# A change to a kernel

A Trainium2 kernel in raw Bass. Each change is traced through the code before it is run; then its result is given, and at the end why.

## The inputs

From the reference program:

~~~python
D_MODEL = 1024
BATCH = 1
SEQ = 256
DEPTH = 2
N_HEADS = 16
HEAD_DIM = D_MODEL // N_HEADS
D_FF = ((8 * D_MODEL // 3 + 127) // 128) * 128
CONV_WIDTH = 3
CHUNK = 64
Q_BLOCK = 128
N_A_LAYERS = DEPTH // 2
N_B_LAYERS = DEPTH - N_A_LAYERS
RMS_EPS = 1e-6
FORGET_BIAS = 3.0
N_MIXERS = 2
N_ATTN_LAYERS = (DEPTH + 1) // 2
N_REC_LAYERS = DEPTH // 2
HEAD_DIM_2 = 64
N_HEADS_2 = D_MODEL // HEAD_DIM_2
N_KV_HEADS = 2
GROUP = N_HEADS_2 // N_KV_HEADS
ATTN_WIDTH = N_HEADS_2 * HEAD_DIM_2
KV_WIDTH = N_KV_HEADS * HEAD_DIM_2
ATTN_IN = 2 * ATTN_WIDTH + 2 * KV_WIDTH
WINDOW = 128
ATTN_BLOCK = 128
ROPE_THETA = 500000.0
ROPE_DIM = HEAD_DIM_2 // 4
REC_HEADS = 8
REC_KEY_DIM = 128
REC_VALUE_DIM = D_MODEL // REC_HEADS
FORGET_DIM = REC_HEADS * REC_KEY_DIM
REC_WIDTH = REC_HEADS * REC_VALUE_DIM
REC_IN = 2 * FORGET_DIM + 2 * REC_WIDTH
REC_CHUNK = 32
NORM_EPS = 1e-6
_drawn_inputs = setup_inputs
def setup_inputs(seed=0):
    out = dict(first_inputs(seed))
    for name, value in second_inputs(seed + 1).items():
        if name != "x":
            out[name + "_2"] = value
    return out
def setup_inputs(seed=0):
    import zlib
    import numpy as np
    out = dict(_drawn_inputs(seed))
    spreads = {}
    factors = {'pre_norm_w_2': 3.141,
     'post_norm_w_2': 4.831,
     'attn_sinks_2': 5.254,
     'rec_lb_logits_2': 2.802,
     'rec_gnorm_w_2': 27.207,
     'attn_b_out_2': 8.0}
    for name, (base, spread) in spreads.items():
        noise = np.random.default_rng([zlib.crc32(name.encode()), seed]).standard_normal(out[name].shape)
        drawn = base * np.exp(spread * noise) if base else spread * noise
        out[name] = __import__('jax').numpy.asarray(drawn.astype(out[name].dtype))
    for name, factor in factors.items():
        out[name] = (out[name] * factor).astype(out[name].dtype)
    return out
~~~

## The kernel

This version passes the check below. Parts that the changes do not touch are left out, as marked.

~~~python
from contextlib import ExitStack
import numpy as np
import concourse.bass as bass
from concourse import mybir
F32 = mybir.dt.float32
F32R = mybir.dt.float32r
BF16 = mybir.dt.bfloat16
I32 = mybir.dt.int32
I8 = mybir.dt.int8
ALU = mybir.AluOpType
ACT = mybir.ActivationFunctionType
AX = mybir.AxisListType
P = 128
D = 1024
T = 256
# ... lines 16 to 21 stand in the diff
KVW = 128
REC_H = 8
EPS = 1e-6
# ... lines 25 to 30 left out
HL = 3
# ... lines 32 to 38 left out
U0, E0 = {}, {}
# ... lines 40 to 42 left out
    U0[_name], E0[_name] = _u, len(V_FREED)
# ... lines 44 to 52 left out
PV = {}
# ... lines 54 to 59 left out
def build(nc, stream, pvec, post_g, x_in, wf, bf, b_in, b_out, sinks, gnorm, pos, out):
    with ExitStack() as ctx:
        def sb(name, shape, dt=F32):
            return ctx.enter_context(nc.sbuf_tensor(name, shape, dt))
        def sem(name):
            return ctx.enter_context(nc.semaphore(name))
# ... lines 66 to 68 left out
        xT_hi = sb("xT_hi", [P, KT, T], F32R)
        xT_lo = sb("xT_lo", [P, KT, T], F32R)
        oT_hi = sb("oT_hi", [P, KT, T], F32R)
        oT_lo = sb("oT_lo", [P, KT, T], F32R)
        h = sb("h", [P, TT, D])
        hn = sb("hn", [P, TT, D])
        qT = sb("qT", [P, KT, T])
        kT = sb("kT", [P, KT, T])
        vt = sb("vt", [P, TT, D])
        gbc = sb("gbc", [P, D])
        pv = sb("pv", [P, NPV])
        arena = sb("arena", [P, 11264])
        ident = sb("ident", [P, P])
# ... lines 82 to 93 stand in the diff
        sink_bc = sb("sink_bc", [P, H])
        gn_bc = sb("gn_bc", [P, P])
        pos_i = sb("pos_i", [P, TT], I32)
        pos_f = sb("pos_f", [P, TT])
# ... lines 98 to 104 stand in the diff
        esink = sb("esink", [P, H, 2])
        rsum = sb("rsum", [P, 2, H, 2])
        lbv = sb("lbv", [P, 5, KT])
        rst = sb("rst", [P, 6, TT * REC_H])
        psC = ctx.enter_context(nc.psum_tensor("psC", [P, 4, 512], F32))
        psD = ctx.enter_context(nc.psum_tensor("psD", [P, 4, 512], F32))
        psD_rows = psD[:, :, :].rearrange("p (t b) n -> p t (b n)", t=TT)
# ... lines 112 to 114 left out
        unit_done = sem("unit_done")
        chunk_freed_v = sem("chunk_freed_v")
        chunk_freed_s = sem("chunk_freed_s")
        x_loaded = [sem(f"x_loaded{i}") for i in range(TT)]
        pv_loaded = sem("pv_loaded")
        small_loaded = sem("small_loaded")
        gbc_loaded = sem("gbc_loaded")
# ... lines 122 to 132 stand in the diff
        scale_spread = sem("scale_spread")
        scale_copied = sem("scale_copied")
        raw_kept = sem("raw_kept")
        rows_done = sem("rows_done")
        xT_turned = sem("xT_turned")
        xT_hi_done = sem("xT_hi_done")
# ... lines 139 to 145 stand in the diff
        rope = {n: sem(f"rope_{n}") for n in ("arg", "sin", "z", "silu", "applied", "q_turned", "q_copied", "k_turned", "k_copied")}
        ffn = [{n: sem(f"ffn{i}_{n}") for n in ("scaled", "centre", "tap1", "gate", "up", "gelu", "g", "g_hi", "g_lo")} for i in range(2)]
        rec = {n: sem(f"rec_{n}") for n in ("v1", "s1", "silu", "ready", "kdiff", "qdiff", "kexp", "qexp", "kx", "qx", "level", "cross", "crossed",
                                            "picked", "o", "osq", "oss", "oguess", "gated", "turned", "ohi", "olo")}
        stored = sem("stored")
        block = ctx.enter_context(nc.Block())
        def region(at, n):
            return arena[:, at:at + n]
        st_abs = [region(384 * i, 384) for i in range(2)]
        st_exp = [region(768 + 384 * i, 384) for i in range(2)]
        st_keep = [region(1536 + 384 * i, 384) for i in range(3)]
# ... lines 157 to 165 stand in the diff
        xs = region(3584, 1024).rearrange("p (g a t) -> p g a t", g=2, a=2)
        qk_tok = region(2304, 2304).rearrange("p (t w) -> p t w", t=TT)
        kdup = region(4608, 512).rearrange("p (t g r d) -> p t g r d", t=TT, g=2, r=2)
        rtmp = region(5120, 1152).rearrange("p (i n d) -> p i n d", i=4, d=ROPE_HALF)
        bin_bc = region(6272, 1280)
        bout_bc = region(7552, 1024)
        ysb = region(8576, 2048).rearrange("p (t n) -> p t n", t=TT)
        gated_t = region(10624, 512).rearrange("p (b n) -> p b n", b=2)
        cum = region(0, 2048)
# ... lines 175 to 179 left out
        hn_T = hn[:, :, :].rearrange("p t (k n) -> p (t k) n", n=T)
# ... lines 181 to 185 left out
        def bank(e, b):
            return psC[:, 2 * (e % 2) + b, :]
        def unit_hi(u):
# ... lines 189 to 194 stand in the diff
            return ap.rearrange("p (b two m) -> p b two m", two=2, m=m)
# ... lines 196 to 200 left out
        def _(sp):
# ... lines 202 to 209 left out
            with sp.Fori(1, whole) as i:
                for s in range(RAW):
# ... lines 212 to 227 stand in the diff
            fills = [(ident_b, 0.0), (neg_tri, -1.0), (neg_ones, -1.0), (mask_stick, 0.0),
                     (mask_causal, 0.0), (mask_window, 0.0)]
            for t, value in fills:
# ... lines 231 to 237 stand in the diff
                nc.gpsimd.memset(half, 1).then_inc(pool_step, 1)
                done += 1
            pool.wait_ge(pool_step, done)
            def keep(view, op, fill, base, pattern, mult):
                return nc.gpsimd.affine_select(out=view, in_=view, compare_op=op, fill=fill, base=base,
                                               pattern=pattern, channel_multiplier=mult)
            keep(ident_b[:, :], ALU.not_equal, 1.0, 0, [[-1, P]], 1).then_inc(consts_pool, 1)
            keep(mask_level[:, 0, :], ALU.not_equal, 1.0, 0, [[-1, P]], 1).then_inc(consts_pool, 1)
            keep(neg_tri[:, :], ALU.is_ge, 0.0, 0, [[-1, P]], 1).then_inc(consts_pool, 1)
            for a in (0, 256):
                keep(mask_stick[:, a:a + P], ALU.is_gt, NEG, 0, [[1, P]], -1).then_inc(consts_pool, 1)
# ... lines 249 to 255 stand in the diff
                done += 1
            pool.wait_ge(pool_step, done)
            for li, m in enumerate(LEVELS[:7]):
# ... lines 259 to 265 stand in the diff
            pool.dma_start(bin_bc, b_in.partition_broadcast(P)).then_inc(bias_loaded, 16)
            pool.dma_start(bout_bc, b_out.partition_broadcast(P)).then_inc(bias_loaded, 16)
# ... lines 268 to 282 left out
        def _(act):
            steps = [0]
            def settle(ins):
                ins.then_inc(act_step, 1)
                steps[0] += 1
                act.wait_ge(act_step, steps[0])
            nsplit = [0]
            def split_hi(u, slot, raw_slot, loads, peeled):
                act.wait_ge(raw_loaded[raw_slot], 16 * loads)
                if not peeled or u >= HL:
                    act.wait_ge(unit_done, u - HL + 1)
                nc.scalar.activation(w_hi[:, slot, :], raw[:, raw_slot, :], ACT.Copy).then_inc(hi_done, 1)
            def split_to(n):
# ... lines 296 to 330 stand in the diff
                chunk_wait(name, c)
                act.wait_ge(row_scale, TT * n + 2)
                nc.scalar.activation(dst, bank(E0[name] + c, 1), ACT.Copy, scale=st[:, 2 * n, 4, 1:2]).then_inc(chunk_freed_s, 1)
# ... lines 334 to 399 left out
            def softmax_attn(w):
                s = sm[w]
                for i in range(H + 5):
# ... lines 403 to 418 left out
                    if i >= 5 and (i - 4) % 2 and (i - 5) // 2 * 2 + 1 < H:
# ... lines 420 to 423 left out
                        else:
                            act.wait_ge(s["out"], 2 * p + 2)
                            src = psC[:, p % 2, 0:T]
# ... lines 427 to 430 left out
            exp_and_ln()
# ... lines 432 to 438 stand in the diff
            split_to(U0["sb_v"] + 2)
# ... lines 440 to 443 left out
            stick()
# ... lines 445 to 456 stand in the diff
            split_to(U0["fox_v"] + 2)
            act.wait_ge(forget["bias"], 1)
            settle(nc.scalar.activation(ftmp[:, 1, :], ftmp[:, 1, :], ACT.Exp, scale=-1.0))
# ... lines 460 to 464 left out
            softmax_attn(0)
# ... lines 466 to 476 stand in the diff
                nc.scalar.activation(zT[:, k, :], zT[:, k, :], ACT.Silu, bias=col("bz", k)).then_inc(rope["silu"], 1)
            exp_and_ln()
            split_to(U0["at_o"] + 3)
            softmax_attn(1)
# ... lines 481 to 486 stand in the diff
            nc.scalar.activation(lbv[:, 1, :], lbv[:, 1, :], ACT.Ln, bias=1.0).then_inc(rec["s1"], 1)
# ... lines 488 to 541 left out
        def _(dve):
            steps = [0]
            def settle(ins):
                ins.then_inc(dve_step, 1)
                steps[0] += 1
                dve.wait_ge(dve_step, steps[0])
# ... lines 548 to 551 left out
            def split_lo(u, slot, raw_slot):
                dve.wait_ge(hi_done, u + 1)
                V.tensor_tensor(w_lo[:, slot, :], raw[:, raw_slot, :], w_hi[:, slot, :].bitcast(F32),
                                ALU.subtract).then_inc(lo_done, 1)
            def split_to(n):
# ... lines 557 to 570 stand in the diff
                    for k in (2 * b, 2 * b + 1):
                        ins = V.scalar_tensor_tensor(xT_lo[:, k, :], psC[:, xbank(n, b), (k % 2) * T:(k % 2) * T + T], col(gain, k),
                                                     xT_hi[:, k, :].bitcast(F32), ALU.mult, ALU.subtract)
# ... lines 574 to 579 stand in the diff
                    dve.wait_ge(ident_made, 1)
                for tt in range(TT):
                    V.tensor_scalar(scale_diag[:, tt * P:tt * P + P], ident[:, :], st[:, 2 * n, 4, tt:tt + 1], None,
                                    ALU.mult).then_inc(diag_made, 1)
            def pre_spread(n):
                dve.wait_ge(scale_spread, n + 1)
                settle(V.tensor_scalar(scale_row[:, :], psD[:, 0, 0:T], -1.0, None, ALU.mult))
            def post(i):
# ... lines 588 to 605 stand in the diff
                chunk_wait(name, c)
                V.tensor_scalar(dst, bank(E0[name] + c, 0), st[:, 2 * n, 4, 0:1], None, ALU.mult).then_inc(chunk_freed_v, 1)
# ... lines 608 to 610 left out
            def evac_features(name, c, dst, scale=None, signal=None, first=0):
                chunk_wait(name, c)
                for b in range(2):
                    k = 4 * (c - first) + 2 * b
                    src, out_ = along(bank(E0[name] + c, b)), dst[:, k:k + 2, :]
# ... lines 616 to 619 left out
                    if signal is not None and b == 0:
                        ins.then_inc(signal, 1)
# ... lines 622 to 628 stand in the diff
                    dve.wait_ge(unit_done, up_done)
# ... lines 630 to 680 left out
            def stick():
                s = sz
                for i in range(H + 5):
# ... lines 684 to 688 left out
                    if 0 <= i - 1 < H:
                        j = i - 1
# ... lines 691 to 698 stand in the diff
                        V.tensor_tensor(oT_lo[:, p, :], psC[:, p % 2, 0:T], oT_hi[:, p, :].bitcast(F32),
                                        ALU.subtract).then_inc(s["olo"], 1)
            def softmax_attn(w):
                s = sm[w]
                for i in range(H + 5):
# ... lines 704 to 721 left out
                    if i >= 5 and (i - 4) % 2 and (i - 5) // 2 * 2 + 1 < H:
                        p = (i - 5) // 2
                        src = psC[:, p % 2, 0:T]
                        if w:
                            dve.wait_ge(s["out"], 2 * p + 2)
                            V.tensor_tensor(gated_t[:, p % 2, :], src, zT[:, p, :], ALU.mult).then_inc(s["gated"], 1)
                            src = gated_t[:, p % 2, :]
                        dve.wait_ge(s["ohi"], p + 1)
                        V.tensor_tensor(oT_lo[:, p, :], src, oT_hi[:, p, :].bitcast(F32), ALU.subtract).then_inc(s["olo"], 1)
            V.memset(ones_row[:, :], 1.0)
# ... lines 732 to 741 stand in the diff
                ins = V.tensor_scalar(ang[:, 0, :, d], pos_f[:, :], float(np.float32(inv_freq[d])), None, ALU.mult)
# ... lines 743 to 772 left out
            split_to(U0["ffn0"] + 2)
# ... lines 774 to 779 stand in the diff
            pre(2, "kv")
            split_to(U0["fox_k"] + 2)
# ... lines 782 to 787 left out
            for k in range(KT):
                dve.wait_ge(xT_hi_done, xt_base(2) + 4 + k + 1)
# ... lines 790 to 807 stand in the diff
            split_to(U0["fox_o"] + 3)
# ... lines 809 to 829 left out
                    ins = V.scalar_tensor_tensor(qk_tok[:, tt, 512 * c:512 * c + 512], bank(E0["at_q"] + c, tt),
                                                 st[:, 8, 4, tt:tt + 1], bin_bc[:, 512 * c:512 * c + 512], ALU.mult, ALU.add)
# ... lines 832 to 907 left out
            for g in range(TT * REC_H):
                ins = V.tensor_tensor_scan(cum[:, P * g:P * g + P], ones_row[:, 0:P], X[0][:, P * g:P * g + P], 0.0,
                                           ALU.mult, ALU.add)
            settle(ins)
# ... lines 912 to 918 stand in the diff
                c4, l4 = level_view(cum, m), level_view(LV, m)
                if li >= 1:
# ... lines 921 to 927 stand in the diff
            def query_side(li):
# ... lines 929 to 967 left out
            for tt in range(TT):
# ... lines 969 to 971 left out
                V.tensor_tensor(X[1][:, rows], psD_rows[:, tt, :], hn[:, tt, :], ALU.mult)
                V.tensor_reduce(rst[:, 0, r], X[0][:, rows].rearrange("p (h v) -> p h v", v=P), AX.X, ALU.add).then_inc(rec["oss"], 1)
# ... lines 974 to 983 stand in the diff
                dve.wait_ge(rec["ohi"], b + 1)
                dst = oT_lo[:, 2 * b:2 * b + 2, :].rearrange("p k t -> p (k t)")
# ... lines 986 to 990 left out
        def _(pe):
            MM = nc.tensor.matmul
            def product3(out, lhs, rhs, start, stop):
                MM(out, lhs[0], rhs[0], start=start, stop=False, skip_group_check=True)
                MM(out, lhs[0], rhs[1], start=False, stop=False, skip_group_check=True)
                return MM(out, lhs[1], rhs[0], start=False, stop=stop, skip_group_check=True)
            def turn(n):
# ... lines 998 to 1005 stand in the diff
# ... lines 1006 to 1009 left out
            def x_wait(n, half):
                pe.wait_ge(xT_lo_done, xt_base(n) + 2 * half + 2)
            def wait_banks(e):
                if e >= 2:
                    pe.wait_ge(chunk_freed_v, V_FREED[e - 2])
                    pe.wait_ge(chunk_freed_s, S_FREED[e - 2])
            def features_half(u, uslot, e, half, xt):
                hi = w_hi[:, uslot, :].rearrange("p (k n) -> p k n", k=4)
                lo = w_lo[:, uslot, :].rearrange("p (k n) -> p k n", k=4)
                pe.wait_ge(lo_done, u + 1)
                for a in range(4):
                    out = psC[:, 2 * (e % 2) + a // 2, (a % 2) * T:(a % 2) * T + T]
                    for k in range(4):
                        kk_ = 4 * half + k
                        ins = product3(out, (hi[:, k, a * P:a * P + P], lo[:, k, a * P:a * P + P]),
                                       (xt[0][:, kk_, :], xt[1][:, kk_, :]), start=(kk_ == 0 and a % 2 == 0),
                                       stop=(kk_ == KT - 1))
                ins.then_inc(unit_done, 1)
            def features(name, n, xt, pre_n=None):
                for c in range(n):
                    e = E0[name] + c
                    wait_banks(e)
                    for half in range(2):
                        u = U0[name] + 2 * c + half
                        if pre_n is not None and c == 0:
                            x_wait(pre_n, half)
                        features_half(u, u % HL, e, half, xt)
                    if pre_n is not None and c == 0:
                        spread_scales(pre_n)
# ... lines 1039 to 1076 left out
            def conv_ffn(layer):
# ... lines 1078 to 1080 left out
                def down(d, u, uslot, par, first, last):
# ... lines 1082 to 1085 left out
                    for tt in range(TT):
                        for c in range(2):
                            for k in range(2):
                                ins = product3(psD[:, 2 * tt + c, :],
# ... lines 1090 to 1097 stand in the diff
                    if j >= 2:
# ... lines 1099 to 1121 left out
                u = u0 + 3 * NJ - 1
# ... lines 1123 to 1128 stand in the diff
                    if i < H:
# ... lines 1130 to 1134 left out
                        MM(z[:, 0:T], kT[p0:p0 + DH, k, 0:P], qT[p0:p0 + DH, k, :], start=False, stop=False, skip_group_check=True)
                        MM(z[:, T:384], kT[p0:p0 + DH, k, P:T], qT[p0:p0 + DH, k, P:T], start=False, stop=False,
# ... lines 1137 to 1147 stand in the diff
                        if j % 2 == 0 and j >= 4:
                            pe.wait_ge(s["olo"], j // 2 - 1)
# ... lines 1150 to 1155 left out
            def softmax_attn(w):
                s = sm[w]
                for i in range(H + 4):
                    if i < H:
                        p0, k = DH * (i % 2), i // 2
                        kk_ = i // 8 if w else k
                        if i >= 2:
                            pe.wait_ge(s["exp"], i - 1)
                        z = psD[:, i % 2, :]
# ... lines 1165 to 1172 stand in the diff
                    if 0 <= i - 2 < H:
# ... lines 1174 to 1192 left out
            pe.wait_ge(sz["olo"], H // 2)
            gather("sb_o", ot)
# ... lines 1195 to 1210 stand in the diff
            pe.wait_ge(chunk_freed_v, V_FREED[E0["fox_q"] + 1])
            pe.wait_ge(chunk_freed_s, S_FREED[E0["fox_q"] + 1])
# ... lines 1213 to 1301 left out
            for tt in range(TT):
                pe.wait_ge(rec["gated"], tt + 1)
                for k in range(KT):
                    at = (k % 2) * T + tt * P
                    nc.tensor.transpose(psC[:, k // 2, at:at + P], X[1][:, tt * D + k * P:tt * D + k * P + P],
                                        ident[:, :]).then_inc(rec["turned"], 1)
            pe.wait_ge(rec["olo"], 4)
            gather("rec_o", ot)
# ... lines 1310 to 1315 stand in the diff
    n = w.shape[1] // 512
    return np.ascontiguousarray(w.reshape(2, 4, P, n, 512).transpose(3, 0, 2, 1, 4)).reshape(2 * n, P, UNIT)
def ffn_units(up, down):
    cols = np.stack([up[:, :FF].reshape(D, NJ, 256), up[:, FF:].reshape(D, NJ, 256)], axis=2)
# ... lines 1320 to 1362 left out
~~~

## The check

Each version is built for the chip and then run in the instruction-level simulator with its race detector on. The run must end, and the outputs must be finite and agree with the reference within bounds. A version can fail by a data race, a semaphore race, a deadlock, NaN or inf, wrong values, a read of memory that it has not written, or a refusal by the build. The simulator fills memory that was never written with NaN and refuses most reads of bytes that still belong to an earlier tile.

## Change 1, to the kernel above

~~~diff
--- before.py
+++ after.py
@@ -16,6 +16,7 @@
 TT = T // P
 KT = D // P
 H = 16
+F2 = 48
 DH = D // H
 FF = 2816
 NJ = FF // 256
@@ -82,12 +83,13 @@
         ident_b = sb("ident_b", [P, P], BF16)
         neg_tri = sb("neg_tri", [P, P])
         neg_ones = sb("neg_ones", [P, P])
+        neg_tri_r = sb("neg_tri_r", [P, P], F32R)
+        neg_ones_r = sb("neg_ones_r", [P, P], F32R)
         mask_stick = sb("mask_stick", [P, 384], BF16)
         mask_causal = sb("mask_causal", [P, 384], BF16)
         mask_window = sb("mask_window", [P, 384], BF16)
         mask_level = sb("mask_level", [P, 8, P], I8)
-        wf_sb = sb("wf_sb", [P, KT, H])
-        bf_sb = sb("bf_sb", [H, 1])
+        bf_sb = sb("bf_sb", [F2, 1])
         ones_row = sb("ones_row", [P, T])
         scale_diag = sb("scale_diag", [P, T])
         scale_row = sb("scale_row", [P, T])
@@ -98,7 +100,7 @@
         ang = sb("ang", [P, 4, TT, ROPE_HALF])
         cosin = sb("cosin", [P, 2, TT, ROPE_HALF])
         eps_t = sb("eps_t", [P, 1])
-        st = sb("st", [P, 12, 6, TT])
+        st = sb("st", [P, 12, 9, TT])
         nmx = sb("nmx", [P, 2, H, 2])
         mx = sb("mx", [P, 2, H, 2])
         sums = sb("sums", [P, 2, H, 2])
@@ -122,11 +124,13 @@
         bias_loaded = sem("bias_loaded")
         ident_made = sem("ident_made")
         consts_pool = sem("consts_pool")
+        consts_act = sem("consts_act")
         consts_dve = sem("consts_dve")
         act_step = sem("act_step")
         dve_step = sem("dve_step")
         pool_step = sem("pool_step")
         norm_ss = sem("norm_ss")
+        norm_half = sem("norm_half")
         norm_guess = sem("norm_guess")
         row_scale = sem("row_scale")
         diag_made = sem("diag_made")
@@ -139,7 +143,7 @@
         xT_lo_done = sem("xT_lo_done")
         h_new = sem("h_new")
         ysum = sem("ysum")
-        sz = {n: sem(f"stick_{n}") for n in ("logit", "abs", "exp", "ln", "keep", "later", "prob", "out", "ohi", "olo")}
+        sz = {n: sem(f"stick_{n}") for n in ("logit", "abs", "exp", "ln", "keep", "split", "later", "prob", "out", "ohi", "olo")}
         sm = [{n: sem(f"{s}_{n}") for n in ("logit", "max", "exp", "norm", "turned", "pT", "out", "gated", "ohi", "olo")}
               for s in ("fox", "win")]
         forget = {n: sem(f"forget_{n}") for n in ("product", "bias", "exp", "ln", "cum")}
@@ -157,9 +161,15 @@
         st_prob = [region(2688 + 384 * i, 384) for i in range(3)]
         sm_p = [region(384 * i, 384) for i in range(3)]
         sm_pT = [region(1152 + 384 * i, 384) for i in range(3)]
-        sel = arena[0:H, 5632:7680].rearrange("p (h n) -> p h n", h=H)
-        ftmp = arena[0:H, 8576:9344].rearrange("p (i t) -> p i t", t=T)
-        neg_f = arena[0:H, 9344:9600]
+        flat = [a[:, :, :].rearrange("p k t -> p (k t)") for a in (xT_hi, xT_lo)]
+        st_khi, st_klo = ([a[:, 384 * i:384 * i + 384] for i in range(3)] for a in flat)
+        wf_sb = region(4608, KT * F2).rearrange("p (k n) -> p k n", k=KT)
+        wf_hi, wf_lo = (a[:, 4:6, :].rearrange("p k t -> p (k t)")[:, 0:KT * F2].rearrange("p (k n) -> p k n", k=KT)
+                        for a in (oT_hi, oT_lo))
+        sel = arena[0:F2, 5632:7680].rearrange("p (h n) -> p h n", h=H)
+        ftmp = arena[0:F2, 8576:9344].rearrange("p (i t) -> p i t", t=T)
+        neg_f = flat[1][0:F2, 0:T]
+        sel_r = flat[0][0:F2, :].rearrange("p (h n) -> p h n", h=H)
         cv = region(0, 2048).rearrange("p (b g a t) -> p b g a t", b=2, g=2, a=2)
         ge = region(2048, 1024).rearrange("p (b n) -> p b n", b=2)
         gf = region(3072, 512)
@@ -189,6 +199,13 @@
             return w_hi[:, u % HL, :]
         def unit_lo(u):
             return w_lo[:, u % HL, :]
+        def rows_wait(i, tt, c):
+            if i in (1, 3):
+                done = 2 * tt + c + 1
+                return (rows_done, ROWS0[i] + done) if done < 4 else (unit_done, U0_END[i])
+            if c == 0:
+                return unit_done, U0_END[i] - 2
+            return (rows_done, ROWS0[i] + 1) if tt == 0 else (unit_done, U0_END[i])
         def xbank(n, b):
             return (2 * (E_FIRST[n] % 2) + b) % 4
         def level_view(ap, m):
@@ -212,16 +229,21 @@
                     load(i * RAW + s, s)
             for u in range(whole * RAW, NU):
                 load(u, u % RAW)
-            sp.wait_ge(h_new, 6 * TT)
-            sp.dma_start(out.rearrange("b (t p) d -> p (b t) d", p=P), h[:, :, :]).then_inc(stored, 16)
-            sp.wait_ge(stored, 16)
+            for tt in range(TT):
+                for c in range(2):
+                    sp.wait_ge(h_new, 2 * TT * 5 + 2 * tt + c + 1)
+                    sp.dma_start(out[0, tt * P:tt * P + P, 512 * c:512 * c + 512], h[:, tt, 512 * c:512 * c + 512]).then_inc(stored, 16)
+            sp.wait_ge(stored, 16 * 2 * TT)
         @block.gpsimd
         def _(pool):
             nc.gpsimd.memset(ident[:, :], 0.0).then_inc(pool_step, 1)
             pool.wait_ge(pool_step, 1)
             nc.gpsimd.affine_select(out=ident[:, :], in_=ident[:, :], compare_op=ALU.not_equal, fill=1.0, base=0,
                                     pattern=[[-1, P]], channel_multiplier=1).then_inc(ident_made, 1)
-            for dst, src in ((wf_sb[:, :, :], wf), (bf_sb[:, :], bf), (pos_i[:, :], pos),
+            nc.gpsimd.memset(wf_sb, 0.0).then_inc(pool_step, 1)
+            nc.gpsimd.memset(bf_sb[:, :], 0.0).then_inc(pool_step, 1)
+            pool.wait_ge(pool_step, 3)
+            for dst, src in ((pos_i[:, :], pos), (wf_sb[:, :, 0:H], wf), (wf_sb[:, :, 32:F2], wf), (bf_sb[0:H, :], bf), (bf_sb[32:F2, :], bf),
                              (sink_bc[:, :], sinks.partition_broadcast(P)), (gn_bc[:, :], gnorm.partition_broadcast(P))):
                 pool.dma_start(dst, src).then_inc(small_loaded, 16)
             pool.dma_start(gbc[:, :], post_g[0].partition_broadcast(P)).then_inc(gbc_loaded, 16)
@@ -231,7 +253,7 @@
                 nc.gpsimd.memset(t[:, :], value).then_inc(pool_step, 1)
             nc.gpsimd.memset(sel, 0.0).then_inc(pool_step, 1)
             nc.gpsimd.memset(mask_level[:, :, :], 0).then_inc(pool_step, 1)
-            done = len(fills) + 3
+            done = len(fills) + 5
             pool.wait_ge(pool_step, done)
             for li, m in enumerate(LEVELS[:7]):
                 half = level_view(mask_level[:, li + 1, :], m)[:, :, 1, :]
@@ -249,7 +271,10 @@
                 keep(mask_causal[:, a:a + P], ALU.is_ge, NEG, 0, [[-1, P]], 1).then_inc(consts_pool, 1)
                 keep(mask_window[:, a:a + P], ALU.is_ge, NEG, 0, [[-1, P]], 1).then_inc(consts_pool, 1)
             keep(mask_window[:, P:2 * P], ALU.is_gt, NEG, 0, [[1, P]], -1).then_inc(consts_pool, 1)
-            keep(sel, ALU.not_equal, 1.0, 0, [[-1, H], [0, P]], 1).then_inc(consts_pool, 1)
+            for base in (0, -32):
+                keep(sel, ALU.not_equal, 1.0, base, [[-1, H], [0, P]], 1).then_inc(pool_step, 1)
+                done += 1
+                pool.wait_ge(pool_step, done)
             for li, m in enumerate(LEVELS[:7]):
                 half = level_view(mask_level[:, li + 1, :], m)[:, :, 1, :]
                 keep(half, ALU.is_ge, 0.0, 0, [[-2 * m, P // (2 * m)], [0, m]], 1).then_inc(pool_step, 1)
@@ -259,7 +284,7 @@
                 half = level_view(mask_level[:, li + 1, :], m)[:, :, 1, :]
                 keep(half, ALU.is_ge, 0.0, m - 1, [[2 * m, P // (2 * m)], [0, m]], -1).then_inc(consts_pool, 1)
             def next_gain(i):
-                pool.wait_ge(h_new, TT * i)
+                pool.wait_ge(h_new, 2 * TT * i)
                 pool.dma_start(gbc[:, :], post_g[i].partition_broadcast(P)).then_inc(gbc_loaded, 16)
             for i in range(1, 5):
                 next_gain(i)
@@ -296,35 +321,43 @@
                 for u in range(nsplit[0], min(n, NU)):
                     split_hi(u, u % HL, u % RAW, u // RAW + 1, True)
                 nsplit[0] = max(nsplit[0], min(n, NU))
-            def rows_guess(n, tt, src, junk):
-                nc.scalar.activation(junk, src, ACT.Square, accum_out=st[:, n, 0, tt:tt + 1]).then_inc(norm_ss, 1)
-                act.wait_ge(norm_ss, TT * n + tt + 1)
-                settle(nc.scalar.activation(st[:, n, 1, tt:tt + 1], st[:, n, 0, tt:tt + 1], ACT.Ln,
-                                            bias=eps_t[:, :], scale=1.0 / D))
-                nc.scalar.activation(st[:, n, 2, tt:tt + 1], st[:, n, 1, tt:tt + 1], ACT.Exp, scale=-0.5).then_inc(norm_guess, 1)
-            def junk(tt):
-                return kT[:, 4 * tt:4 * tt + 4, :].rearrange("p k t -> p (k t)")
+            def mean_square(n, tt, c, src, junk):
+                nc.scalar.activation(junk, src, ACT.Square, scale=D ** -0.5,
+                                     accum_out=st[:, n, c, tt:tt + 1]).then_inc(norm_ss, 1)
+                if c:
+                    act.wait_ge(norm_ss, 2 * (TT * n + tt + 1))
+                    act.wait_ge(norm_half, TT * n + tt + 1)
+                    settle(nc.scalar.activation(st[:, n, 5, tt:tt + 1], st[:, n, 1, tt:tt + 1], ACT.Ln, bias=st[:, n, 2, tt:tt + 1]))
+                    nc.scalar.activation(st[:, n, 6, tt:tt + 1], st[:, n, 5, tt:tt + 1], ACT.Exp, scale=-0.5).then_inc(norm_guess, 1)
+            def junk(tt, c):
+                return kT[:, 4 * tt:4 * tt + 4, :].rearrange("p k t -> p (k t)")[:, 512 * c:512 * c + 512]
             def pre(n, gain):
                 for b in range(4):
                     act.wait_ge(xT_turned, KT * TT * n + KT + 2 * b + 2)
                     src = psC[:, xbank(n, b), :]
-                    if n == 2:
-                        nc.scalar.activation(hn_T[:, 2 * b:2 * b + 2, :].rearrange("p k t -> p (k t)"), src, ACT.Copy).then_inc(raw_kept, 1)
                     for k in (2 * b, 2 * b + 1):
                         ins = nc.scalar.activation(xT_hi[:, k, :], src[:, (k % 2) * T:(k % 2) * T + T], ACT.Copy,
                                                    scale=col(gain, k))
                     ins.then_inc(xT_hi_done, 1)
+                    if n == 2 and b == 3:
+                        for kept in range(4):
+                            act.wait_ge(xT_lo_done, xt_base(n) + kept + 1)
+                            nc.scalar.activation(hn_T[:, 2 * kept:2 * kept + 2, :].rearrange("p k t -> p (k t)"),
+                                                 psC[:, xbank(n, kept), :], ACT.Copy).then_inc(raw_kept, 1)
+            def pre_stats(n):
                 for tt in range(TT):
-                    rows_guess(2 * n, tt, h[:, tt, :], junk(tt))
+                    for c in range(2):
+                        mean_square(2 * n, tt, c, h[:, tt, 512 * c:512 * c + 512], junk(tt, c))
             def post(i):
                 for tt in range(TT):
-                    if i == 4:
-                        act.wait_ge(ysum, tt + 1)
-                        src = ysb[:, tt, :]
-                    else:
-                        act.wait_ge(*((unit_done, U0_END[i]) if tt else (rows_done, i + 1)))
-                        src = psD_rows[:, tt, :]
-                    rows_guess(2 * i + 1, tt, src, junk(tt))
+                    for c in range(2):
+                        if i == 4:
+                            act.wait_ge(ysum, 2 * tt + c + 1)
+                            src = ysb[:, tt, 512 * c:512 * c + 512]
+                        else:
+                            act.wait_ge(*rows_wait(i, tt, c))
+                            src = psD[:, 2 * tt + c, :]
+                        mean_square(2 * i + 1, tt, c, src, junk(tt, c))
             def chunk_wait(name, c):
                 act.wait_ge(unit_done, U0[name] + 2 * c + 2)
             def evac(name, c, dst, n):
@@ -432,7 +465,12 @@
             act.wait_ge(pv_loaded, 16)
             act.wait_ge(consts_dve, 1)
             pre(0, "sb_pre")
+            split_to(U0["sb_qk"] + 2)
+            pre_stats(0)
             split_to(4)
+            act.wait_ge(consts_pool, N_CONSTS)
+            nc.scalar.activation(neg_tri_r[:, :], neg_tri[:, :], ACT.Copy).then_inc(consts_act, 1)
+            nc.scalar.activation(neg_ones_r[:, :], neg_ones[:, :], ACT.Copy).then_inc(consts_act, 1)
             act.wait_ge(rope["arg"], 1)
             nc.scalar.activation(cosin[:, :, :, :], ang[:, 2:4, :, :], ACT.Sin).then_inc(rope["sin"], 1)
             exp_and_ln()
@@ -445,12 +483,19 @@
             split_to(U0["ffn0"] + 1)
             post(0)
             pre(1, "ffn_pre0")
+            split_to(U0["ffn0"] + 2)
+            pre_stats(1)
+            act.wait_ge(small_loaded, 16 * 7)
+            nc.scalar.activation(wf_hi, wf_sb, ACT.Copy).then_inc(consts_act, 1)
             conv_ffn(0)
             exp_and_ln()
             split_to(U0["fox_k"] + 1)
             post(1)
             pre(2, "kv")
+            split_to(U0["fox_k"] + 2)
+            pre_stats(2)
             split_to(U0["fox_k"] + 4)
+            act.wait_ge(forget["product"], 1)
             for k in range(KT):
                 act.wait_ge(raw_kept, k // 2 + 1)
                 nc.scalar.activation(oT_hi[:, k, :], hn_T[:, k, :], ACT.Copy, scale=col("fox_pre", k)).then_inc(xT_hi_done, 1)
@@ -466,11 +511,15 @@
             split_to(U0["ffn1"] + 1)
             post(2)
             pre(3, "ffn_pre1")
+            split_to(U0["ffn1"] + 2)
+            pre_stats(3)
             conv_ffn(1)
             exp_and_ln()
             split_to(U0["at_q"] + 1)
             post(3)
             pre(4, "at_pre")
+            split_to(U0["at_q"] + 2)
+            pre_stats(4)
             split_to(U0["at_o"] + 2)
             for k in range(KT):
                 act.wait_ge(rope["z"], k // 2 + 1)
@@ -481,6 +530,8 @@
             split_to(U0["rec_f"] + 1)
             post(4)
             pre(5, "rec_pre")
+            split_to(U0["rec_f"] + 2)
+            pre_stats(5)
             split_to(U0["rec_f"] + 3)
             act.wait_ge(rec["v1"], 1)
             settle(nc.scalar.activation(lbv[:, 1, :], lbv[:, 1, :], ACT.Exp, scale=-1.0))
@@ -557,14 +608,20 @@
                 for u in range(nsplit[0], min(n, NU)):
                     split_lo(u, u % HL, u % RAW)
                 nsplit[0] = max(nsplit[0], min(n, NU))
+            def half_mean(n, tt):
+                at = slice(tt, tt + 1)
+                dve.wait_ge(norm_ss, 2 * (TT * n + tt) + 1)
+                V.tensor_scalar(st[:, n, 2, at], st[:, n, 0, at], EPS, None, ALU.add).then_inc(norm_half, 1)
             def row_scales(n, tt):
-                c = slice(tt, tt + 1)
-                dve.wait_ge(norm_ss, TT * n + tt + 1)
-                settle(V.tensor_scalar(st[:, n, 3, c], st[:, n, 0, c], 1.0 / D, EPS, ALU.mult, ALU.add))
+                at = slice(tt, tt + 1)
+                dve.wait_ge(norm_ss, 2 * (TT * n + tt + 1))
+                dve.wait_ge(norm_half, TT * n + tt + 1)
+                V.tensor_tensor(st[:, n, 3, at], st[:, n, 1, at], st[:, n, 2, at], ALU.add)
                 dve.wait_ge(norm_guess, TT * n + tt + 1)
-                settle(V.scalar_tensor_tensor(st[:, n, 5, c], st[:, n, 2, c], st[:, n, 2, c], st[:, n, 3, c], ALU.mult, ALU.mult))
-                settle(V.tensor_scalar(st[:, n, 5, c], st[:, n, 5, c], -0.5, 1.5, ALU.mult, ALU.add))
-                return V.tensor_tensor(st[:, n, 4, c], st[:, n, 5, c], st[:, n, 2, c], ALU.mult)
+                y = st[:, n, 6, at]
+                settle(V.tensor_scalar(st[:, n, 7, at], y, -0.5, None, ALU.mult))
+                settle(V.scalar_tensor_tensor(st[:, n, 8, at], y, y, st[:, n, 3, at], ALU.mult, ALU.mult))
+                return V.scalar_tensor_tensor(st[:, n, 4, at], st[:, n, 8, at], 3.0, st[:, n, 7, at], ALU.subtract, ALU.mult)
             def pre(n, gain):
                 for b in range(4):
                     dve.wait_ge(xT_hi_done, xt_base(n) + b + 1)
@@ -574,6 +631,7 @@
                     ins.then_inc(xT_lo_done, 1)
             def pre_scales(n):
                 for tt in range(TT):
+                    half_mean(2 * n, tt)
                     row_scales(2 * n, tt).then_inc(row_scale, 1)
                 dve.wait_ge(row_scale, TT * n + 2)
                 if n == 0:
@@ -588,18 +646,24 @@
                 n = 2 * i + 1
                 dve.wait_ge(gbc_loaded, 16 * (i + 1))
                 for tt in range(TT):
-                    if i == 4:
-                        dve.wait_ge(*((unit_done, U0_END[i]) if tt else (rows_done, i + 1)))
-                        V.tensor_tensor(ysb[:, tt, :], psD_rows[:, tt, :], bout_bc, ALU.add).then_inc(ysum, 1)
-                        dve.wait_ge(ysum, tt + 1)
-                        src = ysb[:, tt, :]
-                    else:
-                        dve.wait_ge(norm_ss, TT * n + tt + 1)
-                        src = psD_rows[:, tt, :]
-                    V.tensor_tensor(hn[:, tt, :], src, gbc[:, :], ALU.mult)
+                    for c in range(2):
+                        cols = slice(512 * c, 512 * c + 512)
+                        if i == 4:
+                            dve.wait_ge(*rows_wait(i, tt, c))
+                            V.tensor_tensor(ysb[:, tt, cols], psD[:, 2 * tt + c, :], bout_bc[:, cols], ALU.add).then_inc(ysum, 1)
+                            dve.wait_ge(ysum, 2 * tt + c + 1)
+                            src = ysb[:, tt, cols]
+                        else:
+                            dve.wait_ge(norm_ss, 2 * (TT * n + tt) + c + 1)
+                            src = psD[:, 2 * tt + c, :]
+                        V.tensor_tensor(hn[:, tt, cols], src, gbc[:, cols], ALU.mult)
+                        if c == 0:
+                            half_mean(n, tt)
                     settle(row_scales(n, tt))
-                    V.scalar_tensor_tensor(h[:, tt, :], hn[:, tt, :], st[:, n, 4, tt:tt + 1], h[:, tt, :], ALU.mult,
-                                           ALU.add).then_inc(h_new, 1)
+                    for c in range(2):
+                        cols = slice(512 * c, 512 * c + 512)
+                        V.scalar_tensor_tensor(h[:, tt, cols], hn[:, tt, cols], st[:, n, 4, tt:tt + 1], h[:, tt, cols], ALU.mult,
+                                               ALU.add).then_inc(h_new, 1)
             def chunk_wait(name, c):
                 dve.wait_ge(unit_done, U0[name] + 2 * c + 2)
             def evac(name, c, dst, n):
@@ -622,7 +686,7 @@
                 ins.then_inc(chunk_freed_v, 1)
                 if signal is not None:
                     dve.wait_ge(chunk_freed_v, V_FREED[E0[name] + c])
-                    V.memset(st[:, 0, 5, :], 0.0).then_inc(signal, 1)
+                    V.memset(st[:, 0, 3, :], 0.0).then_inc(signal, 1)
             def conv_ffn(layer):
                 f, u0, e0 = ffn[layer], U0[f"ffn{layer}"], E0[f"ffn{layer}"]
                 def scaled(j, e, up_done):
@@ -691,8 +755,11 @@
                         dve.wait_ge(s["ln"], j + 1)
                         if j >= 3:
                             dve.wait_ge(s["later"], j - 2)
-                        V.scalar_tensor_tensor(st_keep[j % 3], psD[:, j % 4, 0:384], 0.0, st_exp[j % 2], ALU.max,
-                                               ALU.add).then_inc(s["keep"], 1)
+                        kp, hi, lo = (b[j % 3] for b in (st_keep, st_khi, st_klo))
+                        V.scalar_tensor_tensor(kp, psD[:, j % 4, 0:384], 0.0, st_exp[j % 2], ALU.max, ALU.add).then_inc(s["keep"], 1)
+                        dve.wait_ge(s["keep"], j + 1)
+                        settle(V.tensor_copy(hi, kp))
+                        V.tensor_tensor(lo, kp, hi.bitcast(F32), ALU.subtract).then_inc(s["split"], 1)
                     if i >= 5 and (i - 4) % 2 and (i - 5) // 2 * 2 + 1 < H:
                         p = (i - 5) // 2
                         dve.wait_ge(s["ohi"], p + 1)
@@ -732,10 +799,10 @@
             V.memset(eps_t[:, :], EPS).then_inc(consts_dve, 1)
             dve.wait_ge(pv_loaded, 16)
             pre(0, "sb_pre")
-            split_to(1)
+            split_to(2)
             pre_scales(0)
             split_to(3)
-            dve.wait_ge(small_loaded, 16 * 5)
+            dve.wait_ge(small_loaded, 16 * 7)
             settle(V.tensor_copy(pos_f[:, :], pos_i[:, :]))
             inv_freq = np.float32(ROPE_THETA) ** (-(np.arange(ROPE_HALF, dtype=np.float32) * np.float32(2.0) / np.float32(2 * ROPE_HALF)))
             for d in range(ROPE_HALF):
@@ -774,6 +841,8 @@
             pre_scales(1)
             split_to(U0["ffn0"] + 3)
             pre_spread(1)
+            dve.wait_ge(consts_act, 3)
+            V.tensor_tensor(wf_lo, wf_sb, wf_hi.bitcast(F32), ALU.subtract).then_inc(consts_dve, 1)
             conv_ffn(0)
             split_to(U0["fox_k"] + 1)
             post(1)
@@ -790,18 +859,20 @@
                 V.scalar_tensor_tensor(oT_lo[:, k, :], hn_T[:, k, :], col("fox_pre", k), oT_hi[:, k, :].bitcast(F32),
                                        ALU.mult, ALU.subtract).then_inc(xT_lo_done, 1)
             dve.wait_ge(forget["product"], 1)
-            settle(V.tensor_tensor(ftmp[:, 0, :], psD[0:H, 1, 0:T], scale_row[0:H, :], ALU.mult))
+            settle(V.tensor_tensor(ftmp[:, 0, :], psD[0:F2, 1, 0:T], scale_row[0:F2, :], ALU.mult))
             settle(V.tensor_scalar(ftmp[:, 0, :], ftmp[:, 0, :], bf_sb[:, :], None, ALU.add))
             magnitude(ftmp[:, 1, :], ftmp[:, 0, :]).then_inc(forget["bias"], 1)
             split_to(U0["fox_k"] + 6)
             evac_features("fox_k", 1, kT)
             dve.wait_ge(forget["ln"], 1)
             settle(V.scalar_tensor_tensor(ftmp[:, 2, :], ftmp[:, 0, :], 0.0, ftmp[:, 1, :], ALU.min, ALU.subtract))
-            settle(V.tensor_tensor_scan(ftmp[:, 1, :], ones_row[0:H, :], ftmp[:, 2, :], 0.0, ALU.mult, ALU.add))
-            V.tensor_scalar(neg_f[:, :], ftmp[:, 1, :], -1.0, None, ALU.mult).then_inc(forget["cum"], 1)
+            settle(V.tensor_tensor_scan(ftmp[:, 1, :], ones_row[0:F2, :], ftmp[:, 2, :], 0.0, ALU.mult, ALU.add))
             for c in range(2):
                 split_to(U0["fox_v"] + 2 * c + 4)
                 evac("fox_v", c, vt[:, 0, 512 * c:512 * c + 512], 2)
+            settle(V.tensor_scalar(neg_f, ftmp[:, 1, :], -1.0, None, ALU.mult))
+            V.scalar_tensor_tensor(neg_f[32:F2], ftmp[32:F2, 1, :], -1.0, neg_f[32:F2].bitcast(F32), ALU.mult, ALU.subtract)
+            V.tensor_copy(sel_r, sel).then_inc(forget["cum"], 1)
             for c in range(2):
                 split_to(U0["fox_q"] + 2 * c + 4)
                 evac_features("fox_q", c, qT, QSCALE)
@@ -912,7 +983,7 @@
             evac_features("rec_q", 1, qT)
             settle(V.memset(sc_diag, 0.0))
             dve.wait_ge(rec["s1"], 4)
-            V.memset(st[:, 0, 5, :], 0.0).then_inc(rec["ready"], 1)
+            V.memset(st[:, 0, 3, :], 0.0).then_inc(rec["ready"], 1)
             q_all = qT[:, :, :].rearrange("p k t -> p (k t)")
             def query_diff(li):
                 m = LEVELS[li]
@@ -921,7 +992,7 @@
                     dve.wait_ge(rec["qx"], li)
                     dve.wait_ge(rec["kx"], li)
                 if m == P:
-                    V.memset(st[:, 0, 5, :], 0.0).then_inc(rec["qdiff"], 1)
+                    V.memset(st[:, 0, 3, :], 0.0).then_inc(rec["qdiff"], 1)
                 else:
                     ref = c4[:, :, 0, m - 1:m].to_broadcast([P, T * REC_H // (2 * m), m])
                     V.tensor_tensor(l4[:, :, 1, :], c4[:, :, 1, :], ref, ALU.subtract).then_inc(rec["qdiff"], 1)
@@ -974,10 +1045,10 @@
                 dve.wait_ge(rec["oss"], tt + 1)
                 settle(V.tensor_scalar(rst[:, 3, r], rst[:, 0, r], 1.0 / P, EPS, ALU.mult, ALU.add))
                 dve.wait_ge(rec["oguess"], tt + 1)
+                V.tensor_scalar(rst[:, 5, r], rst[:, 2, r], -0.5, None, ALU.mult)
                 settle(V.tensor_tensor(rst[:, 4, r], rst[:, 2, r], rst[:, 2, r], ALU.mult))
                 settle(V.tensor_tensor(rst[:, 4, r], rst[:, 4, r], rst[:, 3, r], ALU.mult))
-                settle(V.tensor_scalar(rst[:, 4, r], rst[:, 4, r], -0.5, 1.5, ALU.mult, ALU.add))
-                settle(V.tensor_tensor(rst[:, 5, r], rst[:, 4, r], rst[:, 2, r], ALU.mult))
+                settle(V.scalar_tensor_tensor(rst[:, 5, r], rst[:, 4, r], 3.0, rst[:, 5, r], ALU.subtract, ALU.mult))
                 og = X[1][:, rows].rearrange("p (h v) -> p h v", v=P)
                 V.tensor_tensor(og, og, rst[:, 5, r].unsqueeze(2).to_broadcast([P, REC_H, P]), ALU.mult).then_inc(rec["gated"], 1)
             for b in range(4):
@@ -998,8 +1069,11 @@
                 if n == 0:
                     pe.wait_ge(ident_made, 1)
                 for tt in range(TT):
-                    pe.wait_ge(h_new, TT * (n - 1) + tt + 1) if n else pe.wait_ge(x_loaded[tt], 16)
                     for k in range(KT):
+                        if n == 0 and k == 0:
+                            pe.wait_ge(x_loaded[tt], 16)
+                        if n and k % 4 == 0:
+                            pe.wait_ge(h_new, 2 * (TT * (n - 1) + tt) + k // 4 + 1)
                         at = (k % 2) * T + tt * P
                         nc.tensor.transpose(psC[:, xbank(n, k // 2), at:at + P], h[:, tt, k * P:k * P + P], ident[:, :]).then_inc(xT_turned, 1)
             def spread_scales(n):
@@ -1090,8 +1164,8 @@
                                                (gT_hi[:, par, k, tt * P:tt * P + P], gT_lo[:, par, k, tt * P:tt * P + P]),
                                                (hi[:, k, 512 * c:512 * c + 512], lo[:, k, 512 * c:512 * c + 512]),
                                                start=(first and k == 0), stop=(last and k == 1))
-                        if last and tt == 0:
-                            ins.then_inc(rows_done, 1)
+                            if last and (tt, c) != (1, 1):
+                                ins.then_inc(rows_done, 1)
                     ins.then_inc(unit_done, 1)
                 def chunk(j):
                     e, u = e0 + j, u0 + 3 * j - (1 if j else 0)
@@ -1123,6 +1197,7 @@
                 down(NJ - 1, u, u % HL, (NJ - 1) % 2, False, True)
             def stick():
                 s = sz
+                pe.wait_ge(consts_act, 2)
                 pe.wait_ge(chunk_freed_v, V_FREED[E0["sb_v"] + 1])
                 pe.wait_ge(chunk_freed_s, S_FREED[E0["sb_v"] + 1])
                 for i in range(H + 3):
@@ -1137,11 +1212,13 @@
                            skip_group_check=True).then_inc(s["logit"], 1)
                     if 0 <= i - 2 < H:
                         j = i - 2
-                        pe.wait_ge(s["keep"], j + 1)
-                        z, kp = psD[:, j % 4, :], st_keep[j % 3]
-                        MM(z[:, 0:384], neg_tri[:, :], kp, start=False, stop=False, skip_group_check=True)
-                        MM(z[:, P:T], neg_ones[:, :], kp[:, T:384], start=False, stop=True,
-                           skip_group_check=True).then_inc(s["later"], 1)
+                        pe.wait_ge(s["split"], j + 1)
+                        z = psD[:, j % 4, :]
+                        for part in (st_khi[j % 3], st_klo[j % 3]):
+                            MM(z[:, 0:384], neg_tri_r[:, :], part, start=False, stop=False, skip_group_check=True)
+                            ins = MM(z[:, P:T], neg_ones_r[:, :], part[:, T:384], start=False, stop=(part is not st_khi[j % 3]),
+                                     skip_group_check=True)
+                        ins.then_inc(s["later"], 1)
                     if 0 <= i - 3 < H:
                         j = i - 3
                         pe.wait_ge(s["prob"], j + 1)
@@ -1165,8 +1242,8 @@
                         MM(z[:, 0:384], ident_b[:, :], (mask_window if w else mask_causal)[:, :], start=True, stop=False,
                            skip_group_check=True)
                         if not w:
-                            MM(z[:, 0:P], sel[:, i, :], neg_f[:, 0:P], start=False, stop=False, skip_group_check=True)
-                            MM(z[:, P:384], sel[:, i, :], neg_f[:, :], start=False, stop=False, skip_group_check=True)
+                            MM(z[:, 0:P], sel_r[:, i, :], neg_f[:, 0:P], start=False, stop=False, skip_group_check=True)
+                            MM(z[:, P:384], sel_r[:, i, :], neg_f, start=False, stop=False, skip_group_check=True)
                         MM(z[:, 0:P], qT[p0:p0 + DH, k, 0:P], kT[p0:p0 + DH, kk_, 0:P], start=False, stop=False, skip_group_check=True)
                         MM(z[:, P:384], qT[p0:p0 + DH, k, P:T], kT[p0:p0 + DH, kk_, :], start=False, stop=True,
                            skip_group_check=True).then_inc(s["logit"], 1)
@@ -1195,16 +1272,15 @@
             turn(1)
             conv_ffn(0)
             turn(2)
-            features("fox_k", 1, xt, 2)
-            for k in range(KT):
-                MM(psD[0:H, 1, 0:T], wf_sb[:, k, :], xT_hi[:, k, :].bitcast(F32), start=(k == 0), stop=False, skip_group_check=True)
-                ins = MM(psD[0:H, 1, 0:T], wf_sb[:, k, :], xT_lo[:, k, :].bitcast(F32), start=False, stop=(k == KT - 1),
-                         skip_group_check=True)
+            pe.wait_ge(consts_dve, 2)
+            for half in range(2):
+                x_wait(2, half)
+                for k in range(4 * half, 4 * half + 4):
+                    ins = product3(psD[0:F2, 1, 0:T], (wf_hi[:, k, :], wf_lo[:, k, :]), (xT_hi[:, k, :], xT_lo[:, k, :]),
+                                   start=(k == 0), stop=(k == KT - 1))
             ins.then_inc(forget["product"], 1)
-            wait_banks(E0["fox_k"] + 1)
-            for half in range(2):
-                u = U0["fox_k"] + 2 + half
-                features_half(u, u % HL, E0["fox_k"] + 1, half, xt)
+            pe.wait_ge(raw_kept, 4)
+            features("fox_k", 2, xt, 2)
             tokens("fox_v", 2, xt)
             pe.wait_ge(xT_lo_done, xt_base(3))
             features("fox_q", 2, ot)
@@ -1310,6 +1386,7 @@
 N_CONSTS = 2 + 1 + 6 + 1 + 1 + 7
 E_FIRST = [E0[n] for n in ("sb_qk", "ffn0", "fox_k", "ffn1", "at_q", "rec_f")]
 U0_END = [U0["sb_o"] + 4, U0["ffn0"] + 3 * NJ, U0["fox_o"] + 4, U0["ffn1"] + 3 * NJ, U0["at_o"] + 4, U0["rec_o"] + 4]
+ROWS0 = [0, 1, 4, 5, 8, 9]
 def xt_base(n):
     return 4 * n + (8 if n > 2 else 0)
 def column_units(w):
~~~

### Trace

1. The diff in order.
- Constants: `F2 = 48`.
- SBUF: `neg_tri_r` and `neg_ones_r` (F32R) are added, `wf_sb` moves into the arena at 4608, `bf_sb` grows to 48 rows, and `st` grows from 6 to 9 columns.
- Semaphores: `consts_act`, `norm_half` and the stick `split` are added.
- Views: `st_khi`/`st_klo`, `neg_f` and `sel_r` lie over `xT_hi`/`xT_lo`; `wf_hi`/`wf_lo` lie over `oT_hi`/`oT_lo`; `sel` and `ftmp` get 48 rows; `rows_wait` is new.
- SP: the output is stored in four pieces on `h_new`.
- Pool: two memsets and two DMAs are added, `done` starts from `+ 5`, the `sel` select becomes two selects on `pool_step`, and `next_gain` counts by 2·TT.
- ACT: half-row mean squares, `pre_stats`, conversions of the triangle constants after `consts_pool`, `wf_hi`, and a later `raw_kept`.
- DVE: `half_mean`, a new Newton form, half-row `post`, the split of keep, `wf_lo`, and the forget rows.
- PE: `turn` by halves, `rows_done` per half, stick and forget products in hi/lo parts.
- Tail: `ROWS0` is added after `N_CONSTS` and `U0_END`.

2. New names and storage. `neg_tri_r` and `neg_ones_r` add 512 bytes each, the separate `wf_sb` frees 512, and `st` adds 12·3·2·4 = 288. Net growth is about 800 bytes per partition; the total cannot be formed from the printed lines. `wf_hi` needs 8·48 = 384 of the 512 columns in slots 4 and 5. `sel` holds 16·128 = 2048 columns, 5632 to 7680, as before. `wf_sb` covers 4608 to 4992, between the end of `xs` (4608) and `sel`. These bounds fit.

3. Pool's own step counter. Does `done` still match `pool_step`? The increments are: `ident` 1, `wf_sb` 2, `bf_sb` 3, six fills 9, `sel` 10, `mask_level` 11. `done = len(fills) + 5` gives 11. Seven half memsets give 18, the two `sel` selects give 19 and 20, each waited for. The seven first-sided level selects then bring it to 27. The two `sel` selects write the same bytes, and the wait between them orders them. The counter agrees.

4. Small loads. `small_loaded` now counts seven transfers: `pos_i`, two of `wf_sb`, two of `bf_sb`, `sink_bc`, `gn_bc`. The waits ask for `16 * 7`. That is the full total, so no partial count can satisfy it; the Trainium skill's DMA page says that only the full count of 16 per transfer proves landing. The memsets of `wf_sb` and `bf_sb` precede the DMAs through `pool.wait_ge(pool_step, 3)`. This closes.

5. `consts_pool`. Does the removed increment on `sel` still balance its waits? Old increments, counted line by line:
- `ident_b`: 1
- `mask_level[:, 0, :]`: 2
- `neg_tri`: 3
- the loop over `a in (0, 256)` with stick, causal and window: 9
- `mask_window[:, P:2 * P]`: 10
- `sel`: 11
- the last loop over `LEVELS[:7]`, with `.then_inc(consts_pool, 1)`: 18

The constant `N_CONSTS = 2 + 1 + 6 + 1 + 1 + 7` is 18, term for term this list.

6. New increments. The line `keep(sel, ALU.not_equal, 1.0, 0, ...).then_inc(consts_pool, 1)` is replaced by a loop ending in `.then_inc(pool_step, 1)`. The list becomes 2 + 1 + 6 + 1 + 7 = 17. Is `N_CONSTS` lowered? It appears in the last hunk as an unchanged context line, still 18. Could another engine supply the eighteenth? The old code's Pool increments already account for all 18 by themselves, every Pool line of this stretch is printed, and no added line increments `consts_pool`. The only other new constant counters are `consts_act` and `consts_dve`. The semaphore stops at 17.

7. Who waits for 18? The diff adds to ACT, after `split_to(4)`:
`act.wait_ge(consts_pool, N_CONSTS)`
It stands before the `neg_tri_r` copy. ACT reaches it early: `pre(0, "sb_pre")`, `split_to(U0["sb_qk"] + 2)`, `pre_stats(0)`, `split_to(4)`. Each of these must itself be able to end, checked next.

8. The path to that wait. `pre_stats(0)` runs tt = 0: c = 0 raises `norm_ss` to 1; c = 1 raises it to 2 and waits for `norm_ss >= 2` and `norm_half >= 1`. DVE does `pre(0)`, `split_to(2)`, then `half_mean(0, 0)`, which needs `norm_ss >= 1` and raises `norm_half` to 1. DVE's `split_lo` for units 0 and 1 needs `hi_done` 2, which ACT's `split_to(U0["sb_qk"] + 2)` supplies before the statistics if that start is 0, as `split_to(4)` and `split_to(2)` suggest. At tt = 1 the values are `norm_ss` 4 and `norm_half` 2. `split_to(4)` asks `unit_done >= 1` for unit 3, which PE supplies from the first feature unit once `lo_done` 1 and `xT_lo_done` arrive. ACT therefore gets to the `consts_pool` wait.

9. After that wait. With `consts_pool` at 17, ACT never issues the `neg_tri_r` copy, and its queue stays there. `consts_act` stays 0, so PE's `pe.wait_ge(consts_act, 2)` in `stick` cannot pass; `rope["sin"]` and all later ACT work never come. `h_new` does not reach 21, so SP's first output wait also stays. The hang does not depend on the schedule.

10. Could something else be met before it? The `row_scales` write to `st[:, n, 3]` has no wait directly after it, but the same engine then runs the settled `st[:, n, 7]` step before reading it. The Trainium skill's VectorE page warns that a same-engine read after write needs a semaphore, and says one intervening VectorE operation removed the stale read in its measurement. The settle sits on a later instruction of the same in-order queue, so the earlier one is most likely covered; it remains the main residual race question before the hang. `half_mean` signals through `norm_half`, and both ACT and `row_scales` wait on it, which closes that read.

11. Remaining places, briefly. `psD[0:F2, ...]` and the slices `neg_f[32:F2]`, `ftmp[32:F2]` begin at partitions 0 and 32, quadrant starts, and each VectorE instruction's SBUF inputs share that start. `sel_r`, `neg_f`, `wf_hi`, `wf_lo` and the keep parts are F32R against F32R in their products. No operand here is plainly illegal. `turn(1)` waits for `h_new` 1 to 4, matching four half-row increments per `post`. `rows_done` gains three per `conv_ffn`, which fits `ROWS0` steps 1→4 and 5→8.

12. Weighing. The one fault certain on every schedule is `consts_pool` reaching 17 while ACT waits for 18; a same-engine race in `row_scales` is possible but weakly supported, and no build refusal shows. The forecast is a hang, with ACT stopped before `neg_tri_r`.

Verdict before the run: it deadlocks (chance of passing: 3 in 100).

### Result

The version deadlocked.

~~~text
DeadlockException: Deadlock detected!
simulate(): machine quiescent with 46 timeline(s) still parked — deadlock:
  core 0 I-192: parked on SemWait { wait: SyncWait { sync_type: semaphore, id: 133, ant_name: Some("h_new"), wait_mode: sem_ge_imm, wait_value: Some(4), wait_reg: None }, receive_overhead_ns: 8 }
  core 0 I-1951: parked on SemWait { wait: SyncWait { sync_type: semaphore, id: 126, ant_name: Some("scale_spread"), wait_mode: sem_ge_imm, wait_value: Some(1), wait_reg: None }, receive_overhead_ns: 7 }
  core 0 I-290: parked on SemWait { wait: SyncWait { sync_type: semaphore, id: 115, ant_name: Some("consts_pool"), wait_mode: sem_ge_imm, wait_value: Some(18), wait_reg: None }, receive_overhead_ns: 8 }
  core 0 I-4197: parked on SemWait { wait: SyncWait { sync_type: semaphore, id: 115, ant_name: Some("consts_pool"), wait_mode: sem_ge_imm, wait_value: Some(18), wait_reg: None }, receive_overhead_ns: 29 }
[cut]
~~~

## Trying a fix

Steps 5 to 9 found it: the message parks I-290 and I-4197 on `consts_pool` at 18, while Pool supplies 17 since the `sel` selects count on `pool_step`. The waits on `h_new` and `scale_spread` also show; the message is cut. `N_CONSTS` must lose one term.

~~~diff
--- before.py
+++ after.py
@@ -1384,5 +1384,5 @@
             pe.wait_ge(rec["olo"], 4)
             gather("rec_o", ot)
-N_CONSTS = 2 + 1 + 6 + 1 + 1 + 7
+N_CONSTS = 2 + 1 + 6 + 1 + 7
 E_FIRST = [E0[n] for n in ("sb_qk", "ffn0", "fox_k", "ffn1", "at_q", "rec_f")]
 U0_END = [U0["sb_o"] + 4, U0["ffn0"] + 3 * NJ, U0["fox_o"] + 4, U0["ffn1"] + 3 * NJ, U0["at_o"] + 4, U0["rec_o"] + 4]
~~~

The target becomes 17, exactly what Pool supplies, so every constant is still counted. Both `sel` selects finish before the last seven increments, because Pool waits for `pool_step` first, so the full count still covers `sel`. The patch adds no storage or race. The risk is a second fault that the stop hid, in the stick split, the forget rows or the half-row counts; the printed counts agree, so a pass is likely. Chance of passing: 86 in 100.

The patched version failed with a data race.

~~~text
PsumBankConflict: PSUM bank conflict (core 0): PE WRITE(psD) and the earlier PE WRITE(psD) both use PSUM bank 5, partitions 0-31, and nothing orders them: the earlier instruction is PE instruction #2603 and engine PE is only synchronized with PE instructions through #2595. PSUM collision: two Tensor Engine matmuls from different row tiles (stationary operands at SBUF partitions 0 and 64, tiling mode 64x128) write the same PSUM bank quadrant (partitions 0-127 and 0-127) without ordering. The PE array runs different row tiles of one tiling mode concurrently; on trn2 this is NRT error 1004 (PSUM_COLLISION) at 4 or more fp32 columns per matmul and silently wrong sums at 1-2 columns. Order the two with a semaphore wait, or put them on different banks. (neuron-cc's scheduler fences such pairs, in a pass concourse does not run; Tile serializes the accesses to each PSUM bank.)
[cut]
~~~

### A second try, on top of the first

The first fault is gone: nothing parks on `consts_pool`, and another fault that it hid shows. Bank 5 is bank 1 of `psD`, taken by odd heads in `softmax_attn(0)`. There `p0` is 64, so the `qT` product starts at partition 64. Change 1 raised the `sel` product from 16 rows to 48, which likely moved it to a 64-row tile at partition 0. Both products then run in mode 64x128, in two row tiles, on one bank, with no wait; the message, cut at its end, says this of #2603. A repair can take the `sel` product out of that mode. All 128 rows do so: zero rows of `sel` cancel the finite rows left in `xT_lo`. A semaphore would add a wait per head.

~~~diff
--- before.py
+++ after.py
@@ -167,8 +167,8 @@
         wf_hi, wf_lo = (a[:, 4:6, :].rearrange("p k t -> p (k t)")[:, 0:KT * F2].rearrange("p (k n) -> p k n", k=KT)
                         for a in (oT_hi, oT_lo))
-        sel = arena[0:F2, 5632:7680].rearrange("p (h n) -> p h n", h=H)
+        sel = arena[:, 5632:7680].rearrange("p (h n) -> p h n", h=H)
         ftmp = arena[0:F2, 8576:9344].rearrange("p (i t) -> p i t", t=T)
-        neg_f = flat[1][0:F2, 0:T]
-        sel_r = flat[0][0:F2, :].rearrange("p (h n) -> p h n", h=H)
+        neg_f = flat[1][:, 0:T]
+        sel_r = flat[0][:, :].rearrange("p (h n) -> p h n", h=H)
         cv = region(0, 2048).rearrange("p (b g a t) -> p b g a t", b=2, g=2, a=2)
         ge = region(2048, 1024).rearrange("p (b n) -> p b n", b=2)
@@ -871,5 +871,5 @@
                 split_to(U0["fox_v"] + 2 * c + 4)
                 evac("fox_v", c, vt[:, 0, 512 * c:512 * c + 512], 2)
-            settle(V.tensor_scalar(neg_f, ftmp[:, 1, :], -1.0, None, ALU.mult))
+            settle(V.tensor_scalar(neg_f[0:F2], ftmp[:, 1, :], -1.0, None, ALU.mult))
             V.scalar_tensor_tensor(neg_f[32:F2], ftmp[32:F2, 1, :], -1.0, neg_f[32:F2].bitcast(F32), ALU.mult, ALU.subtract)
             V.tensor_copy(sel_r, sel).then_inc(forget["cum"], 1)
~~~

Mask and `sel` products now both take 128 rows, so only the `qT` products are in 64-row mode, all at one start partition per head. The two selects leave rows 48 to 127 of `sel` zero, and `xT_lo` there holds written, finite values. The space in columns is unchanged. The risk is an early use of arena rows 48 to 127 in the left-out lines, or a further hidden fault; neither seems likely, so a pass is expected. Chance of passing: 83 in 100.

The patched version passed the check.

The run confirms that both faults are gone in the simulator; the patched version was not run on a chip. The patch cures the collision: the `sel` product uses 128 rows, so it leaves mode 64x128. It gives up no part of the change and adds no wait. That arena rows 48 to 127 stay free rested on left-out lines. "A semaphore would add a wait per head" is too wide: only the eight odd heads have `p0` at 64.

## Why change 1 failed

For the hang, the code decides: a wait above the sum of all increments cannot pass. In the earlier kernel `sel`'s own increment made the sum 18. `N_CONSTS = 2 + 1 + 6 + 1 + 7` cures this part, and 17 still covers `sel`. A chip would hang too, since the sum is fixed by the program; the Trainium skill's hang page lists unsatisfiable semaphore waits as a cause.

The second fault has another rule, which the race message states: products in different row tiles of one tiling mode run at the same time, so they may not write one PSUM bank and quadrant unordered. Before the change `sel` had 16 rows, which fit a 32-row tile, while the `qT` products had 64 rows, so the two were not of one mode. With `F2 = 48` the `sel` product needs a 64-row tile. On a chip that got past the hang, this is a PSUM collision, error 1004, at these widths.

The trace in hindsight. Step 6 decided the hang, counting 17 against the unchanged 18; steps 7 to 9 followed it. One side remark of step 6 is false: `consts_dve` is not a new counter, since `consts_dve = sem("consts_dve")` is an unchanged context line and the change only adds an increment to it and a wait on it; the count of 17 is not affected. The list in step 7 is incomplete: a second instruction, likely on PE, waited for 18 too, so PE probably stopped before the `consts_act` wait that step 9 names. Step 8 guessed that `U0["sb_qk"]` is 0, and its route through `unit_done` depends on left-out PE lines.

Step 11 looked at start partitions and dtypes of the 48-row operands but not at the row tile that 48 rows give a product. It therefore missed the collision in `softmax_attn(0)`, which the hang hid. The `row_scales` doubt of step 10 is settled: the patched version keeps those lines and passes, and the settled `st[:, n, 7]` step, later on the same in-order queue, covers the earlier write.

To carry over. When an instruction's increment is removed or moves to another semaphore, recount every increment of the old one and compare the sum with the constant its waiters use, even where that constant sits far away as an unchanged line. When a matmul's row count or start partition changes, also check which row tile and tiling mode it now takes, against every other product that writes its PSUM bank.
